# A change to a kernel

A Trainium2 kernel in raw Bass. Each change is traced through the code before it is run; then its result is given, and at the end why.

## The inputs

From the reference program:

~~~python
D_MODEL = 1024
BATCH = 1
SEQ = 256
DEPTH = 2
N_A_LAYERS = DEPTH // 2
N_B_LAYERS = DEPTH - N_A_LAYERS
N_META = 16
EPS = 1e-6
NEG_INF = -1e30
D_FF = 2816
GLA_HEADS = 4
GLA_DK = D_MODEL // 2 // GLA_HEADS
GLA_DV = D_MODEL // GLA_HEADS
GLA_QK = GLA_HEADS * GLA_DK
GLA_V = GLA_HEADS * GLA_DV
GLA_RANK = 16
GLA_TAU = 16.0
GLA_IN = 2 * GLA_QK + 2 * GLA_V + GLA_RANK
CHUNK = 64
N_Q_HEADS = 16
N_KV_HEADS = 4
HEAD_DIM = 64
GROUP = N_Q_HEADS // N_KV_HEADS
WINDOW = 128
ROT_DIM = HEAD_DIM // 4
ROPE_THETA = 500000.0
DEPTH_2 = 1
HG_HEADS = 4
HG_DK = 128
HG_DV = 128
HG_KEY_WIDTH = HG_HEADS * HG_DK
HG_WIDTH = HG_HEADS * HG_DV
HG_CHUNK = 64
MB_HEADS = 8
MB_DH = 64
MB_WIDTH = MB_HEADS * MB_DH
MB_BLOCK = 256
MB_TOPK = 3
MB_QCHUNK = 16
REL_BUCKETS = 32
REL_MAX_DIST = 128
N_GROUPS = 4
EXPERTS_PER_GROUP = 8
N_EXPERTS = N_GROUPS * EXPERTS_PER_GROUP
TOP_K = 2
EXPERT_HIDDEN = 512
MOE_BLOCK = 128
DN_ALPHA = (2.0 * DEPTH_2) ** 0.25
DN_BETA = (8.0 * DEPTH_2) ** -0.25
def setup_inputs(seed=0):
    out = dict(first_inputs(seed))
    for name, value in second_inputs(seed + 1).items():
        if name != "x":
            out[name + "_2"] = value
    return out
def setup_inputs(seed=0):
    import zlib
    import numpy as np
    out = dict(_drawn_inputs(seed))
    spreads = {}
    factors = {'gla_norm': 2.706,
     'kv_norm': 3.182,
     'swa_sinks': 8.0,
     'b_in_2': 8.0,
     'lb_logits_2': 7.995,
     'hg_norm_g_2': 3.565,
     'rel_bias_2': 3.22,
     'b_group_2': 38.335,
     'b_expert_2': 24.197,
     'ln2_b_2': 2.809}
    for name, (base, spread) in spreads.items():
        noise = np.random.default_rng([zlib.crc32(name.encode()), seed]).standard_normal(out[name].shape)
        drawn = base * np.exp(spread * noise) if base else spread * noise
        out[name] = __import__('jax').numpy.asarray(drawn.astype(out[name].dtype))
    for name, factor in factors.items():
        out[name] = (out[name] * factor).astype(out[name].dtype)
    return out
~~~

## The kernel

This version passes the check below. Parts that the changes do not touch are left out, as marked.

~~~python
from contextlib import ExitStack
import numpy as np
import concourse.bass as bass
from concourse import mybir
F32 = mybir.dt.float32
F32R = mybir.dt.float32r
I32 = mybir.dt.int32
U32 = mybir.dt.uint32
ALU = mybir.AluOpType
ACT = mybir.ActivationFunctionType
AX = mybir.AxisListType.X
P = 128
D = 1024
KT = D // P
SEQ = 256
META = 16
TA = SEQ + META
FF = 2816
FT = FF // P
EPS = 1e-6
# ... lines 21 to 23 left out
NEG = -1e30
# ... lines 25 to 29 left out
RAW = 2
PARTS = 4
UNIT = 2 * KT * P
OUT_UNIT = FT * P
HALF = OUT_UNIT // 2
# ... lines 35 to 48 left out
def constants():
# ... lines 50 to 54 left out
    part = np.where(d < 8, i + 8, i - 8)
# ... lines 56 to 71 left out
    own = np.where(t <= s, 0, NEG)
# ... lines 73 to 89 left out
class Stream:
    def __init__(self):
        self.n = 0
    def take(self, n):
        first, self.n = self.n, self.n + n
        return first
class Tiles:
    def __init__(self, uses, banks, n):
        self.banks, self.base = banks, {b: uses[b] for b in banks}
        for i in range(n):
            uses[banks[i % len(banks)]] += 1
    def at(self, i, it=0, body=0):
        b = self.banks[i % len(self.banks)]
        return b, self.base[b] + i // len(self.banks) + it * (body // len(self.banks))
def two_blocks(nc, xT, w_units, w_out_units, w_gate_up, w_down, table, levels, params, rows, out):
    ctx = ExitStack()
    with ctx:
        def sb(name, shape, dt=F32):
            return ctx.enter_context(nc.sbuf_tensor(name, shape, dt))
        def sem(name):
            return ctx.enter_context(nc.semaphore(name))
# ... lines 111 to 113 left out
        zg = sb("zg", [P, KT * TA])
        sq = sb("sq", [P, 2, TA])
        acc = sb("acc", [P, TA])
        var = sb("var", [P, TA])
        std = sb("std", [P, TA])
        rs = sb("rs", [P, TA])
        kT = sb("kT", [P, 2, TA])
        vs = sb("vs", [P, 3, 256])
        small = sb("small", [P, 320])
        cst = sb("cst", [P, NC_COLS])
        par = sb("par", [P, NP_COLS])
        halfg = sb("halfg", [P, 96])
# ... lines 126 to 128 left out
        with before_moe as early:
            def eb(name, shape, dt=F32):
                return early.enter_context(nc.sbuf_tensor(name, shape, dt))
            raw = eb("raw", [P, RAW * OUT_UNIT])
            w_hi = eb("w_hi", [P, PARTS * HALF], F32R)
            w_lo = eb("w_lo", [P, PARTS * HALF], F32R)
            with ExitStack() as ffn_only:
                hid_hi = ffn_only.enter_context(nc.sbuf_tensor("hid_hi", [P, FT * TA], F32R))
                hid_lo = ffn_only.enter_context(nc.sbuf_tensor("hid_lo", [P, FT * TA], F32R))
# ... lines 138 to 141 left out
        ps = [ctx.enter_context(nc.psum_tensor(f"ps{b}", [P, 512], F32)) for b in range(8)]
        bias_rows = nc.dram_tensor("bias_rows", [8, P * 384], F32, kind="Internal").ap()
        def C(name, a=0, b=None, parts=slice(0, P)):
            at, n = C_COLS[name]
            return cst[parts, at + a:at + (n if b is None else b)]
# ... lines 147 to 158 left out
        def tile(buf, m, t, w=TA):
            return buf[:, m * w:m * w + t]
# ... lines 161 to 228 left out
        consts_in, params_in, x_in, levels_in, rows_in, ln2_in = (
            sem(n) for n in ("consts_in", "params_in", "x_in", "levels_in", "rows_in", "ln2_in"))
        bias_out, bias_in, out_stored = sem("bias_out"), sem("bias_in"), sem("out_stored")
        full = [sem(f"full{b}") for b in range(8)]
        evac = [sem(f"evac{b}") for b in range(8)]
        landed = [sem(f"landed{s}") for s in range(RAW)]
        hi_made, lo_made, hw_made = sem("hi_made"), sem("lo_made"), sem("hw_made")
        e_landed = [sem(f"e_landed{s}") for s in range(2 * EXP_UNITS)]
        half_begun = sem("half_begun")
        exp_begun = sem("exp_begun")
# ... lines 239 to 244 stand in the diff
        act_chain, dve_chain = sem("act_chain"), sem("dve_chain")
        soft_made, decay_in, decay_made = (sem(n) for n in ("soft_made", "decay_in", "decay_made"))
        q_roped, neg_max, exp_made, p_ready = (sem(n) for n in ("q_roped", "neg_max", "exp_made", "p_ready"))
        lb_in, lb_exp = sem("lb_in"), sem("lb_exp")
        hg_arg, hg_ln, lvl_in, lvl_exp, lvl_ready = (
            sem(n) for n in ("hg_arg", "hg_ln", "lvl_in", "lvl_exp", "lvl_ready"))
        ln_in, centred, ln_squared, x2_ready = (sem(n) for n in ("ln_in", "centred", "ln_squared", "x2_ready"))
        route_in, route_exp, m_ready, table_ready = (
            sem(n) for n in ("route_in", "route_exp", "m_ready", "table_ready"))
        p_made, pw_made, pw_turned, parts_made, moved = (
            sem(n) for n in ("p_made", "pw_made", "pw_turned", "parts_made", "moved"))
        y_zeroed, silu_made, y_done = (sem(n) for n in ("y_zeroed", "silu_made", "y_done"))
        fin_centred, fin_squared, fin_var, fin_std, out_ready = (
# ... lines 258 to 263 stand in the diff
            plan[f"out{n}"] = (units.take(KT), Tiles(uses, MAIN, KT))
        def tiles(name, banks, n):
            plan[name] = Tiles(uses, banks, n)
        tiles("stat0", [7], 1)
        tiles("bias", [4, 5, 6], 8)
# ... lines 269 to 282 left out
        plan["gout"] = (units.take(4), Tiles(uses, MAIN, 8))
        tiles("stat3", [7], 1)
        tiles("stat4", [7], 1)
        ffn_plan(1)
        tiles("stat5", [7], 1)
        tiles("stat6", [7], 1)
        plan["ks"] = (units.take(1), Tiles(uses, MAIN, 2))
        tiles("krot", [4, 5], 2)
        plan["vs"] = (units.take(1), Tiles(uses, MAIN, 3))
        ffn_plan(2)
        tiles("stat7", [7], 1)
        tiles("stat8", [7], 1)
        plan["sq"] = (units.take(4), Tiles(uses, MAIN, 8))
        tiles("qrot", [4, 5], 8)
        tiles("ss", MAIN, 32)
# ... lines 298 to 324 left out
        N_UNITS = units.n
# ... lines 326 to 330 left out
        for key, val in plan.items():
# ... lines 332 to 334 left out
            first = val[0]
# ... lines 336 to 347 left out
        for kind, _, first, n in runs:
            for u in range(first, first + n):
                is_out[u] = bool(kind)
        def half_size(u):
            return HALF if is_out[u] else UNIT // 2
        def raw_slot(u, a, n):
            return raw[:, (u % RAW) * OUT_UNIT + a:(u % RAW) * OUT_UNIT + a + n]
        def part(w, c, a, n):
            return w[:, (c % PARTS) * HALF + a:(c % PARTS) * HALF + a + n]
        @block.sync
        def _(sp):
            sp.dma_start(h[:, :], xT).then_inc(x_in, 16)
            sp.dma_start(par[:, :], params).then_inc(params_in, 16)
            def load(kind, row, u, it=0):
                n = OUT_UNIT if kind else UNIT
                src = (w_out_units if kind else w_units)[bass.ds(row + RAW * it, 1), :, :]
# ... lines 364 to 366 left out
            for kind, row, first, n in runs:
# ... lines 368 to 372 left out
                row, first, n = row + head, first + head, n - head
# ... lines 374 to 378 left out
            def load_expert(e, slot, wait=None):
                for i in range(EXP_UNITS):
                    if wait is not None:
                        sp.wait_ge(exp_begun, wait + i)
                    if i < 4:
                        src = w_gate_up[bass.ds(e, 1), 2 * P * i:2 * P * (i + 1), :]
                    else:
                        src = w_down[bass.ds(e, 1), 2 * P * (i - 4):2 * P * (i - 3), :]
                    at = slot * EXP_UNITS + i
                    sp.dma_start(ring[:, at * UNIT:(at + 1) * UNIT].rearrange("p (k n) -> p k n", k=2),
                                 src.rearrange("a (k p) n -> p (a k) n", p=P)).then_inc(e_landed[at], 16)
# ... lines 390 to 400 left out
        def _(pool):
            for i in (5, 6, 7):
                pool.wait_ge(evac[plan["bias"].at(i)[0]], plan["bias"].at(i)[1] + 1)
# ... lines 404 to 409 left out
            for i in range(8):
                src = bias_rows[i, 127:127 + P * 383].rearrange("(p n) -> p n", p=P)[:, 0:SEQ]
                pool.dma_start(b_bias[:, i * SEQ:(i + 1) * SEQ], src).then_inc(bias_in, 16)
# ... lines 413 to 419 left out
        def _(pe):
            def mm(out_ap, lhsT, rhs, start, stop):
                return nc.tensor.matmul(out_ap, lhsT, rhs, start=start, stop=stop, skip_group_check=True)
# ... lines 423 to 425 left out
            def free(t):
                if not isinstance(t[1], int) or t[1] > 0:
                    pe.wait_ge(evac[t[0]], t[1])
                return ps[t[0]]
            def taken(t):
                pe.wait_ge(evac[t[0]], t[1] + 1)
            def arrive(u, j, it=0):
                c = 2 * u + j
                pe.wait_ge(lo_made, c + 1 + 2 * RAW * it)
                return c
            def three(out_ap, hi, lo, moving_hi, moving_lo, start, stop):
# ... lines 437 to 443 stand in the diff
                        c = arrive(u, j // (n_tiles // 2), it)
                    bank = free(t)
                    for k in range(kt):
                        a = (j % (n_tiles // 2) * kt + k) * P
                        x = slice((at + k) * TA, (at + k) * TA + w)
                        if x_base is not None and j == 0:
                            pe.wait_ge(x_ready, x_base + k + 1)
                        first, m = three(bank[:, 0:w], part(w_hi, c, a, P), part(w_lo, c, a, P),
                                         src[0][:, x], src[1][:, x], k == 0, k == kt - 1)
# ... lines 453 to 459 stand in the diff
                    for k in range(KT):
                        if k % 4 == 0:
                            c = arrive(u, k // 4)
                        x = slice(k * TA + a, k * TA + a + n)
                        first, m = three(bank[0:n, 0:256], src[0][:, x], src[1][:, x],
                                         part(w_hi, c, k % 4 * 256, 256), part(w_lo, c, k % 4 * 256, 256),
                                         k == 0, k == KT - 1)
# ... lines 467 to 513 stand in the diff
                stat(0, TA)
                for i in range(8):
                    t = plan["bias"].at(i)
                    bank = free(t)
# ... lines 518 to 534 stand in the diff
                bank = free(t)
                mm(bank[:, 0:TA], W("w_gate", i * GDK, (i + 1) * GDK, slice(0, RANK)), g_lr[0:RANK, :],
                   True, True).then_inc(full[t[0]], 1)
# ... lines 538 to 554 left out
            for i in range(GH):
# ... lines 556 to 559 left out
                turn(bank[0:META, 256:384], g_kw[:, i * TA + SEQ:(i + 1) * TA]).then_inc(full[t[0]], 1)
# ... lines 561 to 587 left out
            for i in range(GH):
                taken(plan["o"].at(2 * i + 1))
                t = plan["gst"].at(i)
                bank = free(t)
                mm(bank[:, 0:TA], C("ones"), tile(g_sq, 2 * i, TA), True, False)
# ... lines 593 to 614 stand in the diff
                    taken(plan["sq"][1].at(i))
                    t = plan["qrot"].at(i)
# ... lines 617 to 626 stand in the diff
                S, TT, V = (plan[x] for x in names)
                def scores(g):
                    done(g)
# ... lines 630 to 650 left out
                for g in range(groups):
                    if g + 1 < groups:
                        scores(g + 1)
                    for u in range(4):
# ... lines 655 to 657 left out
                        pe.wait_ge(p_ready, first + 4 * g + u + 1)
# ... lines 659 to 668 left out
            attend(("ss", "sT", "sv"), 8, 0, a_p, TA, a_pT,
                   lambda g, hs, n: s_q[hs, g * SEQ + n * P:g * SEQ + (n + 1) * P],
                   lambda g, hs, key, size: kT[hs, g // 4, key:key + size],
                   lambda g, b, key, size: vs[0:size, key // P, (2 * (g // 4) + b) * 64:(2 * (g // 4) + b) * 64 + 64],
                   lambda n: swa_segs[n],
# ... lines 674 to 683 stand in the diff
                if LEVELS[n]:
                    pe.wait_ge(lvl_ready, n + 1)
                for p in range(2):
# ... lines 687 to 730 left out
            for i in range(4):
# ... lines 732 to 734 left out
                mm(bank[:, 0:SEQ], C("ones"), b_sq[:, i * SEQ:(i + 1) * SEQ], True, True).then_inc(full[t[0]], 1)
# ... lines 736 to 859 left out
        def _(act):
            chain, ahead = [0], [0]
            def did(ins):
                ins.then_inc(act_chain, 1)
                chain[0] += 1
            def own():
                act.wait_ge(act_chain, chain[0])
# ... lines 867 to 887 stand in the diff
            def operands(n, w, gain_of, also=None):
                for m in range(KT):
                    if n:
                        act.wait_ge(h_ready, 8 * (n // 2 - 1) + m + 1)
                    if also is not None:
                        high(m, tile(h, m, w), w, hid_hi, scale=also(m))
# ... lines 894 to 899 stand in the diff
            def root(t, src, dst):
                act.wait_ge(evac[t[0]], t[1] + 1)
# ... lines 902 to 921 stand in the diff
                    tg = T.at(2 * j, it, 4)
                    act.wait_ge(evac[tg[0]], tg[1] + 1)
                    nc.scalar.activation(tile(sg, j, w), tile(sg, j, w), ACT.Silu).then_inc(gate_silu, 1)
                with act.Fori(0, FT // 2 - 1) as it:
# ... lines 926 to 937 stand in the diff
            split_to(plan["in0"][0] + 1)
            act.wait_ge(lb_in, 2)
            nc.scalar.activation(small[:, 0:8], small[:, 0:8], ACT.Exp).then_inc(lb_exp, 1)
# ... lines 941 to 961 left out
            nc.scalar.activation(g_e2, g_e1, ACT.Ln, bias=C("ones", 0, 1)).then_inc(soft_made, 1)
            act.wait_ge(decay_in, 1)
            nc.scalar.activation(g_e0, g_b, ACT.Exp, scale=1.0 / 16).then_inc(decay_made, 1)
            nc.scalar.activation(g_e1, g_b, ACT.Exp, scale=-1.0 / 16).then_inc(decay_made, 1)
            act.wait_ge(decay_in, 2)
            nc.scalar.activation(g_e2, g_e2, ACT.Exp, scale=1.0 / 16).then_inc(decay_made, 1)
# ... lines 968 to 1054 left out
            for i in range(4):
# ... lines 1056 to 1059 left out
                nc.scalar.activation(b_kf[:, i * SEQ:(i + 1) * SEQ], bank[:, 0:SEQ], ACT.Sigmoid, scale=-1.0,
                                     bias=small[:, 12 + i:13 + i]).then_inc(evac[t[0]], 1)
# ... lines 1062 to 1079 left out
            for i in range(4):
# ... lines 1081 to 1083 left out
                nc.scalar.activation(b_a[:, i * SEQ:(i + 1) * SEQ], bank[:, 0:SEQ], ACT.Copy).then_inc(evac[t[0]], 1)
# ... lines 1085 to 1088 left out
            h3 = h[:, :].rearrange("p (m t) -> p m t", m=KT)[:, :, 0:SEQ]
            z3 = zg[:, :].rearrange("p (m t) -> p m t", m=KT)[:, :, 0:SEQ]
            act.wait_ge(centred, 1)
            nc.scalar.activation(z3, h3, ACT.Square).then_inc(ln_squared, 1)
            root(plan["lnvar"].at(0), var[:, 0:SEQ], std[:, 0:SEQ])
            for i in range(4):
                t = plan["xtok"].at(i)
                nc.scalar.activation(m_x[:, (i // 2) * D + (i % 2) * 512:(i // 2) * D + (i % 2) * 512 + 512],
                                     filled(t)[:, :], ACT.Copy).then_inc(evac[t[0]], 1)
# ... lines 1098 to 1104 left out
            nc.scalar.activation(m_xT, filled(t)[:, :], ACT.Copy).then_inc(evac[4], 1)
            with act.Fori(0, n_pairs) as pair:
                for s in range(2):
# ... lines 1108 to 1110 left out
                    nc.scalar.activation(m_sg, ps[5][:, 0:256], ACT.Silu).then_inc(silu_made, 1)
                    act.wait_ge(full[6], E_BASE[6] + b + 1)
                    nc.scalar.activation(m_hT, ps[6][:, 0:256], ACT.Copy).then_inc(ht_made, 1)
                    nc.scalar.activation(m_pT, ps[6][:, 256:512], ACT.Copy).then_inc(evac[6], 1)
                    act.wait_ge(full[4], E_BASE[4] + b + 1)
                    nc.scalar.activation(m_xT, ps[4][:, :], ACT.Copy).then_inc(evac[4], 1)
# ... lines 1117 to 1121 left out
            nc.scalar.activation(small[:, 104:106], small[:, 102:104], ACT.Sqrt).then_inc(fin_std, 1)
            for p in range(2):
                act.wait_ge(out_ready, p + 1)
                act.dma_start(out[0, p * P:(p + 1) * P, :], m_o[:, p * D:(p + 1) * D]).then_inc(out_stored, 16)
# ... lines 1126 to 1132 stand in the diff
                chain[0] += 1
                return chain[0]
            def own(c=None):
                dve.wait_ge(dve_chain, chain[0] if c is None else c)
            def then(ins):
                did(ins)
                own()
            def filled(t):
                dve.wait_ge(full[t[0]], t[1] + 1)
# ... lines 1142 to 1157 stand in the diff
            def to_x(m, src, w):
                dst = tile(x_hi, m, w), tile(x_lo, m, w)
                then(v.tensor_copy(dst[0], src))
                low_part(dst, src).then_inc(x_ready, 1)
            def add_square(n, m, w):
                q = 8 * (n // 2) + m
                dve.wait_ge(sq_made, q + 1)
# ... lines 1165 to 1171 stand in the diff
                v.tensor_scalar(mid, bank[:, 0:w], 1.0 / mean_of, eps, ALU.mult, ALU.add).then_inc(evac[t[0]], 1)
                stds[0] += 1
# ... lines 1174 to 1180 stand in the diff
                src = tile(h, m, w) if src is None else src
                hi = tile(dst[0], m, w).bitcast(F32)
                if factor is None:
                    e = v.tensor_tensor(tile(dst[1], m, w), src, hi, ALU.subtract)
                else:
                    e = v.scalar_tensor_tensor(tile(dst[1], m, w), src, factor, hi, ALU.mult, ALU.subtract)
                e.then_inc(x_ready, 1)
# ... lines 1188 to 1221 stand in the diff
                    tg, tu = T.at(2 * j, it, 4), T.at(2 * j + 1, it, 4)
                    at = it * (2 * TA) + j * TA
                    cols = slice(at, at + w) if isinstance(it, int) else bass.ds(at, w)
                    g, x = tile(sg, j, w), tile(hw, j, w)
                    dve.wait_ge(full[tg[0]], tg[1] + 1)
                    v.tensor_tensor(g, ps[tg[0]][:, 0:w], rs[:, 0:w], ALU.mult).then_inc(evac[tg[0]], 1)
                    dve.wait_ge(full[tu[0]], tu[1] + 1)
                    v.tensor_tensor(x, ps[tu[0]][:, 0:w], rs[:, 0:w], ALU.mult).then_inc(evac[tu[0]], 1)
                    mine(tu)
                    dve.wait_ge(gate_silu, FT * n + 2 * it + j + 1)
                    v.tensor_tensor(hid_hi[:, cols], x, g, ALU.mult)
# ... lines 1233 to 1246 stand in the diff
            did(v.tensor_tensor(small[:, 0:4], l0, small[:, 8:12], ALU.subtract))
            v.tensor_tensor(small[:, 4:8], l1, small[:, 8:12], ALU.subtract).then_inc(lb_in, 1)
            v.tensor_scalar(halfg[:, :], W("gains"), 0.5, None, ALU.mult).then_inc(lb_in, 1)
# ... lines 1250 to 1256 stand in the diff
            sum_squares(TA)
            split_to(plan["in0"][0] + 1)
            inverse_rms(0, TA)
# ... lines 1260 to 1271 left out
            for i in range(8):
                t = plan["r"][1].at(i)
                split_to(plan["r"][0] + i // 2 + 1)
                v.tensor_tensor(tile(g_r, i, TA), filled(t)[:, 0:TA], rs[:, :], ALU.mult).then_inc(evac[t[0]], 1)
                if i == 1:
# ... lines 1277 to 1282 stand in the diff
                        v.tensor_scalar(tile(g_b, n, TA), filled(t)[:, 0:TA], W("b_gate", n, n + 1), None, ALU.add)\
                            .then_inc(evac[t[0]], 1)
            mine(plan["gate"].at(3))
# ... lines 1286 to 1298 left out
            v.tensor_tensor(e4[:, :, SEQ:TA], b4[:, :, TA - 1:TA].to_broadcast([P, GH, META]), b4[:, :, SEQ:TA],
                            ALU.subtract).then_inc(decay_in, 1)
# ... lines 1301 to 1359 left out
            for i in range(GH):
                r = tile(g_kw, i, TA)
                stds[0] += 1
                dve.wait_ge(std_made, stds[0])
# ... lines 1364 to 1381 left out
            for i in range(2):
                t = plan["ks"][1].at(i)
                v.tensor_tensor(tile(s_kraw, i, TA), filled(t)[:, 0:TA], rs[:, :], ALU.mult).then_inc(evac[t[0]], 1)
            split_to(plan["in2"][0])
            for i in range(2):
                t = plan["krot"].at(i)
                bank = filled(t)
                v.tensor_tensor(tile(s_krot, i, TA), bank[:, 0:TA], C("sin"), ALU.mult).then_inc(evac[t[0]], 1)
# ... lines 1390 to 1399 left out
            def rotate(i):
# ... lines 1401 to 1406 left out
                v.tensor_tensor(x, bank[:, 0:SEQ], C("sin", 0, SEQ), ALU.mult).then_inc(evac[t[0]], 1)
# ... lines 1408 to 1410 left out
            for j in range(4):
                split_to(plan["sq"][0] + j + 1)
                for i in (2 * j, 2 * j + 1):
# ... lines 1414 to 1419 stand in the diff
            rotate(6)
            rotate(7)
            def attend(names, groups, first, pb, pitch, widths, mask_of, sinks, between=None):
# ... lines 1423 to 1444 left out
                for g in range(groups):
# ... lines 1446 to 1448 left out
                    dve.wait_ge(exp_made, first + g + 1)
# ... lines 1450 to 1469 left out
            for i in range(8):
                last = v.tensor_tensor(b_bias[:, i * SEQ:(i + 1) * SEQ], b_bias[:, i * SEQ:(i + 1) * SEQ], C("ninf"), ALU.add)
# ... lines 1472 to 1497 left out
            for n in range(8):
# ... lines 1499 to 1504 left out
                if n < 7:
                    last = v.tensor_tensor(d3[:, :, 1, :], b3[:, :, 1, :], ref, ALU.subtract)
                else:
                    last = v.tensor_copy(d3[:, :, 1, :], b3[:, :, 1, :])
# ... lines 1509 to 1578 left out
            h3 = h[:, :].rearrange("p (m t) -> p m t", m=KT)[:, :, 0:SEQ]
# ... lines 1580 to 1823 left out
~~~

## The check

Each version is built for the chip and then run in the instruction-level simulator with its race detector on. The run must end, and the outputs must be finite and agree with the reference within bounds. A version can fail by a data race, a semaphore race, a deadlock, NaN or inf, wrong values, a read of memory that it has not written, or a refusal by the build. The simulator fills memory that was never written with NaN and refuses most reads of bytes that still belong to an earlier tile.

## Change 1, to the kernel above

~~~diff
--- before.py
+++ after.py
@@ -239,6 +239,7 @@
         ht_made, w_taken, yhi_made = sem("ht_made"), sem("w_taken"), sem("yhi_made")
         sq_made, sq_used, std_made = sem("sq_made"), sem("sq_used"), sem("std_made")
         squared, sums_made = sem("squared"), sem("sums_made")
+        eps_set, eps_made, turned_back = sem("eps_set"), sem("eps_made"), sem("turned_back")
         xhi_made, scaled = sem("xhi_made"), sem("scaled")
         gate_silu, hid_made = sem("gate_silu"), sem("hid_made")
         x_ready, h_ready = sem("x_ready"), sem("h_ready")
@@ -258,6 +259,7 @@
             sem(n) for n in ("fin_centred", "fin_squared", "fin_var", "fin_std", "out_ready"))
         units, uses = Stream(), [0] * 8
         MAIN = [0, 1, 2, 3]
+        G_INDEX = {0: 0, 1: 2, 2: 3, 3: 5}
         plan = {}
         def ffn_plan(n):
             plan[f"in{n}"] = (units.take(FT), Tiles(uses, MAIN, 2 * FT))
@@ -437,7 +439,24 @@
                 first = mm(out_ap, hi, moving_hi, start, False)
                 mm(out_ap, hi, moving_lo, False, False)
                 return first, mm(out_ap, lo, moving_hi, False, stop)
-            def project(u, T, i, src, w, it=0, body=0, kt=KT, n_tiles=2, at=0, x_base=None):
+            def project_as_made(u, T, i, src, w, x_base):
+                ts = [T.at(i), T.at(i + 1)]
+                cs = [arrive(u, j) for j in range(2)]
+                banks = [free(t) for t in ts]
+                for k in range(KT):
+                    x = slice(k * TA, k * TA + w)
+                    pe.wait_ge(x_ready, x_base + k + 1)
+                    for j in range(2):
+                        first, m = three(banks[j][:, 0:w], part(w_hi, cs[j], k * P, P), part(w_lo, cs[j], k * P, P),
+                                         src[0][:, x], src[1][:, x], k == 0, k == KT - 1)
+                        if (k, j) in ((0, 0), (KT - 1, 1)):
+                            first.then_inc(half_begun, 1)
+                        if k == KT - 1:
+                            m.then_inc(full[ts[j][0]], 1)
+            def project(u, T, i, src, w, it=0, body=0, kt=KT, n_tiles=2, at=0, x_base=None, between=None):
+                if x_base is not None and n_tiles == 2:
+                    project_as_made(u, T, i, src, w, x_base)
+                    return
                 for j in range(n_tiles):
                     t = T.at(i + j, it, body)
                     if j % (n_tiles // 2) == 0:
@@ -453,7 +472,9 @@
                         if j % (n_tiles // 2) == 0 and k == 0:
                             first.then_inc(half_begun, 1)
                     m.then_inc(full[t[0]], 1)
-            def project_tokens(u, T, i, src, spans):
+                    if j == 0 and between is not None:
+                        between()
+            def project_tokens(u, T, i, src, spans, between=None):
                 for j, (a, n) in enumerate(spans):
                     t = T.at(i + j)
                     bank = free(t)
@@ -467,47 +488,58 @@
                         if (j, k) in ((0, 0), (len(spans) - 1, 4)):
                             first.then_inc(half_begun, 1)
                     m.then_inc(full[t[0]], 1)
+                    if j == 0 and between is not None:
+                        between()
+            def stat_begin(n, w):
+                t = plan[f"stat{n}"].at(0)
+                bank = free(t)
+                pe.wait_ge(sq_used, 7 * (n // 2 + 1))
+                mm(bank[:, 0:w], C("ones"), acc[:, 0:w], True, False)
+            def stat_end(n, w):
+                t = plan[f"stat{n}"].at(0)
+                pe.wait_ge(sq_made, 8 * (n // 2 + 1))
+                mm(ps[t[0]][:, 0:w], C("ones"), sq[:, 1, 0:w], False, True).then_inc(full[t[0]], 1)
             def stat(n, w, columns=False):
                 t = plan[f"stat{n}"].at(0)
-                if n % 2:
-                    pe.wait_ge(sq_used, 8 * (n // 2 + 1))
-                else:
-                    pe.wait_ge(sums_made, n // 2 + 1)
+                pe.wait_ge(sums_made, n // 2 + 1)
                 bank = free(t)
-                m = mm(bank[:, 0:w], C("ones"), acc[:, 0:w], True, True)
+                for i in range(2):
+                    m = mm(bank[:, 0:w], C("ones"), tile(zg, i, w), i == 0, i == 1)
                 if columns:
                     for s, (a, size) in enumerate(((0, P), (P, P), (SEQ, META))):
-                        m = mm(bank[0:size, 300 + s:301 + s], acc[:, a:a + size], C("ones", 0, 1), True, True)
+                        for i in range(2):
+                            m = mm(bank[0:size, 300 + s:301 + s], zg[:, i * TA + a:i * TA + a + size],
+                                   C("ones", 0, 1), i == 0, i == 1)
                 m.then_inc(full[t[0]], 1)
             X, HID = (x_hi, x_lo), (hid_hi, hid_lo)
             def ffn(n, x_base, w, between=None):
                 u0, T = plan[f"in{n}"]
                 project(u0, T, 0, X, w, x_base=x_base)
-                if between is not None:
-                    between()
-                project(u0 + 1, T, 2, X, w)
+                project(u0 + 1, T, 2, X, w, between=between)
                 with pe.Fori(1, FT // RAW) as it:
                     for j in range(RAW):
                         project(u0 + j, T, 2 * j, X, w, it, 2 * RAW)
                 u1, T = plan[f"out{n}"]
-                with pe.Fori(0, KT // 4) as it2:
-                    for j in range(4):
-                        t = T.at(j, it2, 4)
-                        bank = free(t)
-                        if j == 0:
-                            pe.wait_ge(hid_made, FT * (n + 1) - 1)
-                        for k in range(FT):
-                            if j == 0 and k == FT - 1:
-                                pe.wait_ge(hid_made, FT * (n + 1))
-                            if k % (FT // 2) == 0:
-                                c = arrive(u1 + j, k // (FT // 2), 2 * it2)
-                            a = k % (FT // 2) * P
-                            x = slice(k * TA, k * TA + w)
-                            first, m = three(bank[:, 0:w], part(w_hi, c, a, P), part(w_lo, c, a, P),
-                                             hid_hi[:, x], hid_lo[:, x], k == 0, k == FT - 1)
-                            if k % (FT // 2) == 0:
-                                first.then_inc(half_begun, 1)
-                        m.then_inc(full[t[0]], 1)
+                for j in range(KT):
+                    t = T.at(j)
+                    bank = free(t)
+                    if j == 0:
+                        pe.wait_ge(hid_made, FT * (n + 1) - 1)
+                    for k in range(FT):
+                        if j == 0 and k == FT - 1:
+                            pe.wait_ge(hid_made, FT * (n + 1))
+                        if j == KT - 1 and k == FT // 2 - 1:
+                            stat_begin(2 * G_INDEX[n] + 1, w)
+                        if k % (FT // 2) == 0:
+                            c = arrive(u1 + j, k // (FT // 2))
+                        a = k % (FT // 2) * P
+                        x = slice(k * TA, k * TA + w)
+                        first, m = three(bank[:, 0:w], part(w_hi, c, a, P), part(w_lo, c, a, P),
+                                         hid_hi[:, x], hid_lo[:, x], k == 0, k == FT - 1)
+                        if k % (FT // 2) == 0:
+                            first.then_inc(half_begun, 1)
+                    m.then_inc(full[t[0]], 1)
+                stat_end(2 * G_INDEX[n] + 1, w)
             def first_stat():
                 pe.wait_ge(consts_in, 16)
                 pe.wait_ge(params_in, 16)
@@ -518,17 +550,15 @@
                     mm(bank[:, 0:384], W("rel_bias", i, i + 1, slice(0, 32)).to_broadcast([32, P]),
                        C("onehot", 0, 384, slice(0, 32)), True, True).then_inc(full[t[0]], 1)
             ffn(0, 0, TA, first_stat)
-            stat(1, TA)
             u0, T = plan["r"]
             project(u0, T, 0, X, TA, x_base=8)
-            stat(2, TA, True)
             t = plan["lr"].at(0)
             bank = free(t)
             for k in range(KT):
                 m = mm(bank[0:RANK, 0:TA], W("w_lr", k * RANK, (k + 1) * RANK), h[:, k * TA:(k + 1) * TA],
                        k == 0, k == KT - 1)
             m.then_inc(full[t[0]], 1)
-            project(u0 + 1, T, 2, X, TA)
+            project(u0 + 1, T, 2, X, TA, between=lambda: stat(2, TA, True))
             taken(plan["lr"].at(0))
             for i in range(GH):
                 t = plan["gate"].at(i)
@@ -593,22 +623,20 @@
                 mm(bank[:, 0:TA], C("ones"), tile(g_sq, 2 * i + 1, TA), False, True).then_inc(full[t[0]], 1)
             u0, T = plan["gout"]
             for j in range(4):
-                project(u0 + j, T, 2 * j, X, TA, x_base=None if j else 16)
-            stat(3, TA)
+                project(u0 + j, T, 2 * j, X, TA, x_base=None if j else 16,
+                        between=(lambda: stat_begin(3, TA)) if j == 3 else None)
+            stat_end(3, TA)
             ffn(1, 24, TA, lambda: stat(4, TA))
-            stat(5, TA)
             u0, T = plan["ks"]
             project(u0, T, 0, HID, TA, x_base=32)
-            stat(6, TA, True)
             u0, T = plan["vs"]
-            project_tokens(u0, T, 0, HID, ((0, P), (P, P), (SEQ, META)))
+            project_tokens(u0, T, 0, HID, ((0, P), (P, P), (SEQ, META)), lambda: stat(6, TA, True))
             for i in range(2):
                 taken(plan["ks"][1].at(i))
                 t = plan["krot"].at(i)
                 bank = free(t)
                 mm(bank[:, 0:TA], C("rot"), tile(s_kraw, i, TA), True, True).then_inc(full[t[0]], 1)
             ffn(2, 40, SEQ)
-            stat(7, SEQ)
             u0, T = plan["sq"]
             def rotate(j):
                 for i in (2 * j, 2 * j + 1):
@@ -617,10 +645,9 @@
                     bank = free(t)
                     mm(bank[:, 0:SEQ], C("rot"), s_q[:, i * SEQ:(i + 1) * SEQ], True, True).then_inc(full[t[0]], 1)
             for j in range(4):
-                project(u0 + j, T, 2 * j, X, SEQ, x_base=None if j else 48)
-                if j == 0:
-                    stat(8, SEQ)
-                else:
+                project(u0 + j, T, 2 * j, X, SEQ, x_base=None if j else 48,
+                        between=(lambda: stat(8, SEQ)) if j == 1 else None)
+                if j:
                     rotate(j - 1)
             rotate(3)
             def attend(names, groups, first, pb, pitch, pT, q_of, k_of, v_of, segs, done, lag=0):
@@ -674,10 +701,10 @@
                    lambda g: pe.wait_ge(q_roped, g + 1), lag=1)
             u0, T = plan["sout"]
             for j in range(4):
-                project(u0 + j, T, 2 * j, X, SEQ, x_base=None if j else 56)
-            stat(9, SEQ)
+                project(u0 + j, T, 2 * j, X, SEQ, x_base=None if j else 56,
+                        between=(lambda: stat_begin(9, SEQ)) if j == 3 else None)
+            stat_end(9, SEQ)
             ffn(3, 64, SEQ, lambda: stat(10, SEQ))
-            stat(11, SEQ)
             def level(n):
                 if n == 0:
                     taken(plan["hq"][1].at(3))
@@ -867,21 +894,23 @@
             def filled(t):
                 act.wait_ge(full[t[0]], t[1] + 1)
                 return ps[t[0]]
+            def split_half(u, j, it=0):
+                n = half_size(u)
+                c = 2 * u + j
+                act.wait_ge(landed[u % RAW], 16 * (u // RAW + 1) + 16 * it)
+                if not isinstance(it, int) or c >= PARTS:
+                    act.wait_ge(half_begun, c - PARTS + 2 + 2 * RAW * it)
+                nc.scalar.activation(part(w_hi, c, 0, n), raw_slot(u, j * n, n), ACT.Copy).then_inc(hi_made, 1)
             def split(u, it=0):
-                n = half_size(u)
-                act.wait_ge(landed[u % RAW], 16 * (u // RAW + 1) + 16 * it)
-                for j in range(2):
-                    c = 2 * u + j
-                    if not isinstance(it, int) or c >= PARTS:
-                        act.wait_ge(half_begun, c - PARTS + 2 + 2 * RAW * it)
-                    nc.scalar.activation(part(w_hi, c, 0, n), raw_slot(u, j * n, n), ACT.Copy).then_inc(hi_made, 1)
-            def split_to(u):
-                while ahead[0] <= min(u, N_UNITS - 1):
-                    split(ahead[0])
+                split_half(u, 0, it)
+                split_half(u, 1, it)
+            def split_to(u, halves=2):
+                while ahead[0] < min(2 * u + halves, 2 * N_UNITS):
+                    split_half(ahead[0] // 2, ahead[0] % 2)
                     ahead[0] += 1
             def square(q, src, w):
-                if q >= 2:
-                    act.wait_ge(sq_used, q - 1)
+                if q % 8 >= 2:
+                    act.wait_ge(sq_used, 7 * (q // 8) + q % 8 - 1)
                 nc.scalar.activation(sq[:, q % 2, 0:w], src, ACT.Square).then_inc(sq_made, 1)
             def high(m, src, w, dst=x_hi, **scale):
                 nc.scalar.activation(tile(dst, m, w), src, ACT.Copy, **scale).then_inc(xhi_made, 1)
@@ -894,6 +923,9 @@
                     else:
                         high(m, tile(h, m, w), w, scale=gain_of(m))
                     nc.scalar.activation(tile(zg, m, w), tile(h, m, w), ACT.Square).then_inc(squared, 1)
+                if n:
+                    nc.scalar.activation(sq[:, 0, 0:w], var[:, 0:w], ACT.Square,
+                                         scale=float((EPS * D / P) ** 0.5)).then_inc(eps_made, 1)
                 if also is not None:
                     for m in range(KT):
                         high(m, tile(h, m, w), w, scale=gain_of(m))
@@ -902,20 +934,31 @@
                 nc.scalar.activation(dst, src, ACT.Sqrt).then_inc(std_made, 1)
             def root_stat(n, w, columns=False):
                 t = plan[f"stat{n}"].at(0)
+                bank = filled(t)
+                if n == 0:
+                    act.wait_ge(eps_set, 1)
                 if columns:
-                    act.wait_ge(evac[t[0]], t[1] + 1)
-                    nc.scalar.activation(small[:, 252:255], small[:, 248:251], ACT.Sqrt)
-                root(t, var[:, 0:w], std[:, 0:w])
+                    nc.scalar.activation(small[:, 252:254], bank[:, 300:302], ACT.Sqrt, scale=1.0 / D)
+                    nc.scalar.activation(small[0:META, 254:255], bank[0:META, 302:303], ACT.Sqrt, scale=1.0 / D)
+                if n % 2 or n == 0:
+                    nc.scalar.activation((var if n else std)[:, 0:w], bank[:, 0:w], ACT.Sqrt, bias=small[:, 264:265],
+                                         scale=1.0 / D).then_inc(evac[t[0]], 1)
+                else:
+                    nc.scalar.activation(std[:, 0:w], bank[:, 0:w], ACT.Sqrt, scale=1.0 / D).then_inc(evac[t[0]], 1)
             def branch_out(name, n, g, table, w, per=2):
                 u0, T = plan[name]
+                nc.scalar.preload_act_table(ACT.Sqrt)
                 for m in range(KT):
                     split_to(u0 + m // per + 1)
+                    if m == KT - 1:
+                        split_to(u0 + m // per + 2, 1)
                     t = T.at(m)
                     bank = filled(t)
                     square(8 * (n // 2) + m, bank[:, 0:w], w)
                     nc.scalar.activation(tile(zg, m, w), bank[:, 0:w], ACT.Copy,
                                          scale=gain(g, m, table)).then_inc(evac[t[0]], 1)
                 root_stat(n, w)
+                split_to(u0 + (KT - 1) // per + 2)
             def ffn(n, g, w):
                 u0, T = plan[f"in{n}"]
                 def gate(j, it):
@@ -926,12 +969,11 @@
                     for j in range(2):
                         gate(j, it)
                         split(u0 + j + 2, it)
-                ahead[0] = u0 + FT
+                ahead[0] = 2 * (u0 + FT)
                 for j in range(2):
                     gate(j, FT // 2 - 1)
                     split_to(u0 + FT + j)
-                branch_out(f"out{n}", 2 * g_index[n] + 1, g, halfg, w, 1)
-            g_index = {0: 0, 1: 2, 2: 3, 3: 5}
+                branch_out(f"out{n}", 2 * G_INDEX[n] + 1, g, halfg, w, 1)
             act.wait_ge(params_in, 16)
             act.wait_ge(x_in, 16)
             operands(0, TA, lambda m: gain(0, m))
@@ -1126,7 +1168,7 @@
             act.wait_ge(out_stored, 32)
         @block.vector
         def _(dve):
-            chain, ahead, stds, highs, sums = [0], [0], [0], [0], [0]
+            chain, ahead, stds, highs, sums, turns = [0], [0], [0], [0], [0], [0]
             v = nc.vector
             def did(ins):
                 ins.then_inc(dve_chain, 1)
@@ -1142,16 +1184,18 @@
                 return ps[t[0]]
             def mine(t):
                 dve.wait_ge(evac[t[0]], t[1] + 1)
+            def split_half(u, j, it=0):
+                n = half_size(u)
+                c = 2 * u + j
+                dve.wait_ge(hi_made, c + 1 + 2 * RAW * it)
+                v.tensor_tensor(part(w_lo, c, 0, n), raw_slot(u, j * n, n), part(w_hi, c, 0, n).bitcast(F32),
+                                ALU.subtract).then_inc(lo_made, 1)
             def split(u, it=0):
-                n = half_size(u)
-                for j in range(2):
-                    c = 2 * u + j
-                    dve.wait_ge(hi_made, c + 1 + 2 * RAW * it)
-                    v.tensor_tensor(part(w_lo, c, 0, n), raw_slot(u, j * n, n), part(w_hi, c, 0, n).bitcast(F32),
-                                    ALU.subtract).then_inc(lo_made, 1)
-            def split_to(u):
-                while ahead[0] <= min(u, N_UNITS - 1):
-                    split(ahead[0])
+                split_half(u, 0, it)
+                split_half(u, 1, it)
+            def split_to(u, halves=2):
+                while ahead[0] < min(2 * u + halves, 2 * N_UNITS):
+                    split_half(ahead[0] // 2, ahead[0] % 2)
                     ahead[0] += 1
             def low_part(dst, src):
                 return v.tensor_tensor(dst[1], src, dst[0].bitcast(F32), ALU.subtract)
@@ -1165,7 +1209,7 @@
                 if m == 0:
                     v.tensor_copy(acc[:, 0:w], sq[:, q % 2, 0:w]).then_inc(sq_used, 1)
                 else:
-                    dve.wait_ge(sq_used, q)
+                    dve.wait_ge(sq_used, 7 * (n // 2) + m)
                     v.tensor_tensor(acc[:, 0:w], acc[:, 0:w], sq[:, q % 2, 0:w], ALU.add).then_inc(sq_used, 1)
             def inverse_root(t, w, mean_of, eps, mid, root, dst):
                 bank = filled(t)
@@ -1174,7 +1218,15 @@
                 dve.wait_ge(std_made, stds[0])
                 then(v.reciprocal(dst, root))
             def inverse_rms(n, w):
-                inverse_root(plan[f"stat{n}"].at(0), w, D, EPS, var[:, 0:w], std[:, 0:w], rs[:, 0:w])
+                mine(plan[f"stat{n}"].at(0))
+                then(v.reciprocal(rs[:, 0:w], (var if n % 2 else std)[:, 0:w]))
+            def turn_back(w):
+                own()
+                then(v.reciprocal(acc[:, 0:w], var[:, 0:w]))
+                h3 = h[:, :].rearrange("p (m t) -> p m t", m=KT)[:, :, 0:w]
+                q = acc[:, 0:w].rearrange("p (a t) -> p a t", a=1).to_broadcast([P, KT, w])
+                v.tensor_tensor(h3, h3, q, ALU.mult).then_inc(turned_back, 1)
+                turns[0] += 1
             def low(m, w, factor=None, dst=(x_hi, x_lo), src=None):
                 highs[0] += 1
                 dve.wait_ge(xhi_made, highs[0])
@@ -1188,34 +1240,45 @@
             def sum_squares(w):
                 sums[0] += 1
                 dve.wait_ge(squared, 8 * sums[0])
-                squares = zg[:, :].rearrange("p (m t) -> p t m", m=KT)[:, 0:w, :]
-                v.tensor_reduce(acc[:, 0:w], squares, AX, ALU.add).then_inc(sums_made, 1)
+                z4 = zg[:, :].rearrange("p (m t) -> p m t", m=KT)
+                then(v.tensor_tensor(z4[:, 0:4, 0:w], z4[:, 0:4, 0:w], z4[:, 4:8, 0:w], ALU.add))
+                last = v.tensor_tensor(z4[:, 0:2, 0:w], z4[:, 0:2, 0:w], z4[:, 2:4, 0:w], ALU.add)
+                if sums[0] > 1:
+                    then(last)
+                    dve.wait_ge(eps_made, sums[0] - 1)
+                    last = v.tensor_tensor(tile(zg, 0, w), tile(zg, 0, w), sq[:, 0, 0:w], ALU.add)
+                last.then_inc(sums_made, 1)
             def inverse_rms_columns(n, w):
-                t = plan[f"stat{n}"].at(0)
-                bank = filled(t)
-                v.tensor_scalar(small[:, 248:250], bank[:, 300:302], 1.0 / D, EPS, ALU.mult, ALU.add)
-                v.tensor_scalar(small[0:META, 250:251], bank[0:META, 302:303], 1.0 / D, EPS, ALU.mult, ALU.add)
                 inverse_rms(n, w)
                 then(v.reciprocal(small[:, 256:259], small[:, 252:255]))
             def residual(name, n, w, factor_of=None, dst=(x_hi, x_lo), per=2):
                 u0, T = plan[name]
                 for m in range(KT):
                     split_to(u0 + m // per + 1)
-                    add_square(n, m, w)
-                inverse_rms(n, w)
+                    if m < KT - 1:
+                        add_square(n, m, w)
+                split_to(u0 + (KT - 1) // per + 2, 1)
+                if n == 11:
+                    inverse_rms(n, w)
+                else:
+                    mine(plan[f"stat{n}"].at(0))
                 for m in range(KT):
                     mine(T.at(m))
                 steps = []
                 for m in range(KT + 2):
                     if m < KT:
-                        z = tile(zg, m, w)
-                        steps.append(did(v.tensor_tensor(z, z, rs[:, 0:w], ALU.mult)))
+                        if n == 11:
+                            e = v.tensor_tensor(tile(zg, m, w), tile(zg, m, w), rs[:, 0:w], ALU.mult)
+                        else:
+                            e = v.tensor_tensor(tile(h, m, w), tile(h, m, w), var[:, 0:w], ALU.mult)
+                        steps.append(did(e))
                     if 1 <= m <= KT:
                         own(steps[m - 1])
                         v.tensor_tensor(tile(h, m - 1, w), tile(h, m - 1, w), tile(zg, m - 1, w), ALU.add)\
                             .then_inc(h_ready, 1)
                     if m >= 2:
                         low(m - 2, w, factor_of and factor_of(m - 2), dst)
+                split_to(u0 + (KT - 1) // per + 2)
             def ffn_in(n, w):
                 u0, T = plan[f"in{n}"]
                 def hidden(j, it):
@@ -1233,14 +1296,21 @@
                     v.tensor_tensor(x, x, g, ALU.mult).then_inc(hw_made, 1)
                     dve.wait_ge(hw_made, FT * n + 2 * it + j + 1)
                     low_part((hid_hi[:, cols], hid_lo[:, cols]), x).then_inc(hid_made, 1)
-                with dve.Fori(0, FT // 2 - 1) as it:
+                for j in range(2):
+                    hidden(j, 0)
+                    split(u0 + j + 2)
+                if n:
+                    turn_back(w)
+                with dve.Fori(1, FT // 2 - 1) as it:
                     for j in range(2):
                         hidden(j, it)
                         split(u0 + j + 2, it)
-                ahead[0] = u0 + FT
+                ahead[0] = 2 * (u0 + FT)
                 for j in range(2):
                     hidden(j, FT // 2 - 1)
                     split_to(u0 + FT + j)
+            did(v.memset(small[:, 252:255], 1.0))
+            v.memset(small[:, 264:265], EPS).then_inc(eps_set, 1)
             dve.wait_ge(params_in, 16)
             l0, l1 = W("lb_logits", 0, 4), W("lb_logits", 4, 8)
             then(v.tensor_tensor(small[:, 8:12], l0, l1, ALU.max))
@@ -1250,7 +1320,6 @@
             then(v.tensor_scalar(small[:, 12:16], W("b_in", 4, 8), -1.0, None, ALU.mult))
             lr3, gn3 = (x.rearrange("p (k n) -> p k n", k=KT) for x in (W("w_lr"), W("gains", 2 * KT, 3 * KT)))
             did(v.tensor_tensor(lr3, lr3, gn3.to_broadcast([P, KT, RANK]), ALU.mult))
-            did(v.memset(small[:, 248:251], 1.0))
             dve.wait_ge(x_in, 16)
             for m in range(KT):
                 low(m, TA, gain(0, m))
@@ -1277,6 +1346,8 @@
                     t = plan["lr"].at(0)
                     v.tensor_tensor(g_lr[0:RANK, :], filled(t)[0:RANK, 0:TA], rs[0:RANK, :], ALU.mult)\
                         .then_inc(evac[t[0]], 1)
+                if i == 2:
+                    turn_back(TA)
                 if i == 3:
                     for n in range(GH):
                         t = plan["gate"].at(n)
@@ -1414,6 +1485,8 @@
                     t = plan["sq"][1].at(i)
                     v.tensor_tensor(s_q[:, i * SEQ:(i + 1) * SEQ], filled(t)[:, 0:SEQ], rs[:, 0:SEQ], ALU.mult)\
                         .then_inc(evac[t[0]], 1)
+                if j == 1:
+                    turn_back(SEQ)
                 if j:
                     rotate(2 * j - 2)
                     rotate(2 * j - 1)
~~~

### Trace

1. Hunks in order.
   - Semaphores `eps_set`, `eps_made` and `turned_back` are added. `G_INDEX` moves to the shared scope.
   - PE: `project_as_made` holds two banks open and takes `x_ready` per k. `between` hooks appear in `project` and `project_tokens`. `stat_begin`/`stat_end` split the odd statistics. `stat` takes two `zg` tiles, and the out loop is unrolled. The call sites follow.
   - ACT: `split_half` and `split_to(u, halves)`; `square` counts 7 per branch; `operands` makes an eps term in `sq[:, 0]`; `root_stat` reads the bank itself; `branch_out` splits further ahead.
   - DVE: `split_half`, `add_square`, `inverse_rms`, `turn_back`, `sum_squares`, `residual`, a peeled first `hidden` trip, and memsets of `small[:, 252:255]` and `small[:, 264:265]`.

2. Algebra. `residual` now forms h' = h·var + gain·y, where `var` holds y's rms, so h' = var·(true h). `operands` adds (EPS·D/P)·var², which the ones matmul sums over 128 partitions to EPS·D·var². `root_stat` for even n then gives sqrt(mean h'² + EPS·var²), and the norm of h' equals the norm of true h. `turn_back` multiplies by 1/var. Branches 1 and 7 return in the r and sq projections. Branches 3, 5 and 9 return in ffn 1, 2 and 3 (`if n:`). Branch 11 takes `rs` directly. The algebra closes.

3. Nothing waits on `turned_back`. Is the h write ordered before the next DVE read in `residual`? In ffn, later `hidden` trips wait on `hw_made`, which is raised by later DVE instructions. The kernel already orders `hid_hi` before `low_part` by that same kind of later increment. The Trainium skill (PSUM page) states that the VectorE queue is strict FIFO. PE's lr read of `h` comes before `turn_back` because `g_lr` at i == 1 waits on the lr bank. The ACT squares are covered by `squared`.

4. Counts for `sq`. Branch b: `add_square` runs m = 0..6, seven increments. `square` at m = 2 waits for 7b+1 and at m = 7 for 7b+6, which are the last uses of their slots. `stat_begin` waits for 7(b+1). `stat_end` waits for `sq_made` 8(b+1) and reads `sq[:, 1]`, the slot of m = 7. ACT's later write of `sq[:, 0]` for eps comes after `root_stat`, which waited for the bank filled after those reads. The counts agree.

5. PSUM. Bank 7 is open from `stat_begin` to `stat_end` while banks 0–3 take the other groups. In `stat`, each column group starts and stops before the next. The PSUM page says that `first_mm` clears bits and not data, so the finished columns 0:272 survive. ACT reads rows 0:16 of column 302, which are the rows written, and the memset fills the rest of `small[:, 254]`. `eps_set` orders both memsets ahead of ACT. Other uses of columns 252 to 264 of `small` are in left-out lines.

6. The weight ring. Half c occupies slot c % 4, and ACT's `split_half` waits `half_begun` for c − 4 + 2 = c − 2. PE raises `half_begun` twice per unit, so unit q's first half raises it to 2q+1. Does this hold through the out projection of ffn 0? Let u0 be its first unit, with 8 units u0..u0+7, `per=1`.
   - m = 6: `split_to(u0 + 7)` needs at most c − 2 = 2u0+13, PE's first half of unit u0+6. This is met.
   - m = 7: `split_to(u0 + 8)` needs at most 2u0+15, the first half of unit u0+7, raised at j = 7, k = 0.
   - `split_to(u0 + 9, 1)`: c = 2u0+18 needs 2u0+16, the second half of unit u0+7, raised at k = 11.

   PE stops at k = 10 in `stat_begin` for `sq_used` = 7. That needs ACT's square of m = 6 and DVE's add of m = 6, both before their m = 7 splits. This part advances.

7. After the loop ACT runs `root_stat(n, w)` and then the new last line, `split_to(u0 + (KT - 1) // per + 2)`. With `halves=2` the bound is 2(u0+9)+2 = 2u0+20, so one half remains, c = 2u0+19. Its wait is `half_begun` ≥ 2u0+17. After the whole out projection PE has raised 2u0+16. The missing increment is the first half of unit u0+8. Is that one free to come?

8. The next projection on PE after `ffn(0, ...)` is `project(u0, T, 0, X, TA, x_base=8)` for r, which goes to `project_as_made`. It issues `pe.wait_ge(x_ready, x_base + k + 1)`, here 9, before the first `three` and so before `first.then_inc(half_begun, 1)`.
   - `x_ready` is 8 after the first operands. The ninth comes from `low(0, ...)` in `residual`.
   - `low` waits `dve.wait_ge(xhi_made, highs[0])` with 9.
   - The ninth `xhi_made` comes from ACT's `high` in the next `operands`.

9. Could that `operands` stand before the blocked split in ACT's order? For n = 2 it waits `h_ready` ≥ 1. That is raised in `residual` only after `mine(plan["stat1"].at(0))`, which needs the `evac` from ACT's `root_stat(1)` inside the same `branch_out`. The new split follows `root_stat` directly in that function, so `operands` must come after it. The left-out call lines cannot place it between.

   Could the raised count be larger than reckoned? `project`, the unrolled out loop (k = 0 and 11) and `project_as_made` ((0,0) and (7,1)) each raise two per unit. The clamp `2 * N_UNITS` is far off, since many units follow r.

10. The cycle is: ACT waits on `half_begun`, PE on `x_ready`, DVE on `xhi_made`, and `xhi_made` needs ACT. On DVE the matching `split_to` stands after the `low` loop, where it would be harmless; on ACT it stands before `operands`. The same holds with `per=2`, where unit u0+5's second half needs unit u0+4's first half begun.

11. Remaining places. The peeled `hidden(j, 0)` and `split(u0 + j + 2)` use the same counts as trip 0 of the old loop. `project_as_made` takes two free MAIN banks and both halves of unit u0+8, which were split at m = 7. The broadcast multiply in `turn_back` and the ACT bias column are ordinary SBUF operands on their engines.

12. The arithmetic and the counts of `sq`, bank 7 and the eps columns hold on the printed lines. The fault in steps 7–10 is certain on every schedule and is met at the end of the first feed-forward block. The run stops with ACT, PE and DVE each waiting on the next.

Verdict before the run: it deadlocks (chance of passing: 4 in 100).

### Result

The version deadlocked.

~~~text
DeadlockException: Deadlock detected!
simulate(): machine quiescent with 53 timeline(s) still parked — deadlock:
  core 0 I-12347: parked on SemWait { wait: SyncWait { sync_type: semaphore, id: 128, ant_name: Some("lo_made"), wait_mode: sem_ge_reg, wait_value: None, wait_reg: Some("SP_tmp_136") }, receive_overhead_ns: 0 }
  core 0 I-1331: parked on SemWait { wait: SyncWait { sync_type: semaphore, id: 159, ant_name: Some("x_ready"), wait_mode: sem_ge_imm, wait_value: Some(9), wait_reg: None }, receive_overhead_ns: 29 }
~~~

## Trying a fix

Trace steps 7 to 10 found it: PE is parked on x_ready 9, which needs ACT's ninth xhi_made, behind the new last split in branch_out. The lo_made line, whose wait register is named SP_tmp_136, is downstream. That half must follow the eight high copies.

~~~diff
--- before.py
+++ after.py
@@ -915,4 +915,6 @@
             def high(m, src, w, dst=x_hi, **scale):
                 nc.scalar.activation(tile(dst, m, w), src, ACT.Copy, **scale).then_inc(xhi_made, 1)
+                if m == KT - 1 and ahead[0] % 2:
+                    split_to(ahead[0] // 2)
             def operands(n, w, gain_of, also=None):
                 for m in range(KT):
@@ -959,5 +961,4 @@
                                          scale=gain(g, m, table)).then_inc(evac[t[0]], 1)
                 root_stat(n, w)
-                split_to(u0 + (KT - 1) // per + 2)
             def ffn(n, g, w):
                 u0, T = plan[f"in{n}"]
~~~

After branch_out, ahead[0] is odd, so the eighth high makes exactly the missing half, for HID operands too. PE can then get x_ready and raise half_begun, and DVE's matching split stands after its low loop. The risks are left-out code that makes the operands after branch 11 without high, and a second fault around the unwaited turned_back, which this deadlock could have hidden. Chance of passing: 77 in 100.

The patched version deadlocked.

~~~text
DeadlockException: Deadlock detected!
simulate(): machine quiescent with 10 timeline(s) still parked — deadlock:
  Core 0: PE waits for ACT, ACT waits for PE.
  The program has branches, so an instruction said to be still to come may never run.
  Core 0: PE is stuck at I-3338 (EventSemaphore, just before kernel.py:424): evac0 (Sem117) is 40 and must be >= 41. ACT I-8664 (Activation, kernel.py:1042) would add 1, but comes 8 instructions after I-8653, where ACT is stuck; 46 more instructions would add to it.
  Core 0: ACT is stuck at I-8653 (Activation, kernel.py:943): full7 (Sem116) is 10 and must be >= 11. PE I-3373 (Matmult, kernel.py:424) would add 1, but comes 33 instructions after I-3338, where PE is stuck; 26 more instructions would add to it.
[cut]
~~~

### A second try, on top of the first

The first deadlock is gone; another, which it hid, now shows. ACT needs full7 ≥ 11 at the column root of `root_stat(6, TA, True)`, and PE needs evac0 ≥ 41. `Tiles.at` starts each group at bank 0, so vs tile 0 reuses the bank of ks tile 0. DVE frees that one by multiplying with `rs`, which needs `stat(6)`. The change hung `stat(6)` behind vs tile 0. Recounted with single waits fused: 1 statistic wait after 24 matmuls, then 8 matmuls, which are the 33 instructions reported. The ACT adder named for evac0 is likely the later vs copy; the message is cut before DVE. `stat(6)` must run before vs takes a bank. The other hooks follow a tile in bank 2 or, for `stat_begin(3)` and `stat_begin(9)`, need no freed bank.

~~~diff
--- before.py
+++ after.py
@@ -631,5 +631,6 @@
             project(u0, T, 0, HID, TA, x_base=32)
             u0, T = plan["vs"]
-            project_tokens(u0, T, 0, HID, ((0, P), (P, P), (SEQ, META)), lambda: stat(6, TA, True))
+            stat(6, TA, True)
+            project_tokens(u0, T, 0, HID, ((0, P), (P, P), (SEQ, META)))
             for i in range(2):
                 taken(plan["ks"][1].at(i))
~~~

stat(6) needs sums_made and a free bank 7, and neither rests on vs: ACT already stands at the root, past its squares. The root then gives DVE rs, ks frees bank 0 and vs proceeds, in the order used before the change. Bank counts stay the same. What remains is code not yet reached: the statistics of the later branches, turn_back in the sq projection and in ffn 2 and 3, and the step after branch 11, where a left-out line may still clash. Chance of passing: 77 in 100.

The patched version passed the check.

The pass confirms both repairs together; the patched version was not run on a chip. It cures both faults. It gives up ACT's last split ahead of the high copies, and `stat(6)` behind the first `vs` tile. In the first try, "must follow the eight high copies" is too strict: the first copy already lets PE reach `half_begun`. In the second, "starts each group at bank 0" holds for groups on MAIN, not for every group. Its "need no freed bank" is false: `stat_begin(3)` and `stat_begin(9)` follow tile 6 in bank 2, which must first be freed of tile 2, and `stat_begin` itself calls `free` on bank 7. These hooks are safe because ACT empties tile 2 in `branch_out` without the result of that statistic. Both rested partly on left-out call lines.

## Why change 1 failed

The rule is from the code: a wait must not need an increment that lies behind work the waiting engine itself issues later. Before the change, ACT's splits in `branch_out` ended with unit u0+8 (for `per=1`), whose last half needs `half_begun` 2u0+15, which the out projection raises by itself.

The second fault has the same rule in PSUM: a statistic must not stand behind a tile that waits for a bank emptied only with that statistic's result. Before the change `stat(6, TA, True)` was issued between `ks` and `vs`, so `rs` never depended on a `vs` bank.

Both cycles follow from the program's own waits, so a chip would hang too.

The trace in hindsight. Steps 6 to 10 decided the first deadlock, and they hold. Step 11 passed over the `vs` projection, whose first tile shares bank 0 with `ks` and came before `stat(6, TA, True)`; the second run showed that deadlock once the first was gone. The DVE call that makes `rs` there is left out. The other uses of `small` in step 5 rested on left-out lines; the pass of the patched version shows no clash in the simulator. Step 3's queue-order argument for `h` is settled by the pass for the simulator only.

To carry over. When an engine is made to prefetch further across a phase boundary, recompute the counter its slot-free wait needs and check that the increment does not lie behind work the same engine issues later; do the same for PSUM banks when a statistic is moved behind a projection.
